# A change to a kernel

A Trainium2 kernel in Tile. Each change is traced through the code before it is run; then its result is given, and at the end why.

## The inputs

From the reference program:

~~~python
D_MODEL = 1024
BATCH = 1
SEQ = 256
DEPTH = 2
HEAD_DIM = 64
A_HEADS = 6
B_HEADS = 5
C_HEADS = 5
MIX_WIDTH = (A_HEADS + B_HEADS + C_HEADS) * HEAD_DIM
DILATED_PATTERNS = ((128, 1), (512, 4), (2048, 16))
MLA_Q_RANK = 256
MLA_KV_RANK = 128
MLA_NOPE_DIM = 64
MLA_ROPE_DIM = 32
MLA_V_DIM = HEAD_DIM
IDX_HEADS = 8
IDX_DIM = 64
IDX_ROPE_DIM = 32
TOPK_MAX = 256
D_FF = 2816
MACARON_WEIGHT = 0.5
N_BUCKETS = 32
MAX_DISTANCE = 128
ROPE_THETA = 10000.0
QBLOCK = 128
RMS_EPS = 1e-6
N_MOD = 9
NEG_INF = -1e30
IN_SPLITS = (A_HEADS * HEAD_DIM, A_HEADS * HEAD_DIM, A_HEADS * HEAD_DIM,
             MLA_Q_RANK, MLA_KV_RANK, MLA_ROPE_DIM,
             C_HEADS * HEAD_DIM, C_HEADS * HEAD_DIM, C_HEADS * HEAD_DIM,
             IDX_HEADS * IDX_DIM, IDX_DIM, IDX_HEADS)
IN_WIDTH = sum(IN_SPLITS)
kernel_name = 'hybrid_dilated_mla_dsa_macaron_adaln'
~~~

The reference program's inputs, by name, type and shape:

~~~text
x: float32 [1, 256, 1024]
c: float32 [1, 1024]
positions: int32 [1, 256]
rel_bias: float32 [32, 11]
ada_w: float32 [2, 1024, 9216]
ada_b: float32 [2, 9216]
norm_ffn1: float32 [2, 1024]
ffn1_w_gu: float32 [2, 1024, 5632]
ffn1_w_down: float32 [2, 2816, 1024]
norm_mix: float32 [2, 1024]
w_in: float32 [2, 1024, 3112]
mla_q_norm: float32 [2, 256]
mla_w_uq: float32 [2, 256, 480]
mla_kv_norm: float32 [2, 128]
mla_w_ukv: float32 [2, 128, 640]
idx_k_norm: float32 [2, 64]
w_out: float32 [2, 1024, 1024]
norm_ffn2: float32 [2, 1024]
ffn2_w_gu: float32 [2, 1024, 5632]
ffn2_w_down: float32 [2, 2816, 1024]
final_norm: float32 [1024]
~~~

## The kernel

This version passes the check below. Parts that the changes do not touch are left out, as marked.

~~~python
from contextlib import ExitStack
import numpy as np
import concourse.bass as bass
import concourse.tile as tile
from concourse import mybir
from concourse._compat import with_exitstack
from concourse.masks import make_identity
F32 = mybir.dt.float32
F32R = mybir.dt.float32r
I32 = mybir.dt.int32
AF = mybir.ActivationFunctionType
ALU = mybir.AluOpType
PSUM = bass.MemoryType.PSUM
DRAM = bass.MemoryType.DRAM
P = 128
DEPTH = 2
D = 1024
KD = D // P
T = 256
NT = T // P
DFF = 2816
NB = DFF // 256
HD = 64
AH, BH, CH = 6, 5, 5
EPS = 1e-6
HP = 400
NEG = -1e30
TOPK = T // 4
IDXH = 8
QA, KA, VA, CQ, CKV, KR, QC, KC, VC, IQ, IK, IW = (
    0, 384, 768, 1152, 1408, 1536, 1568, 1888, 2208, 2528, 3040, 3104)
IN_W = 3112
G1W = 488
SH1, SC1, G1, SH2, SC2, G2, SH3, SC3, G3 = range(9)
MOD_COLS = (SH1, SC1, SH2, SC2, SH3, SC3)
NCOLS = 8 + DEPTH * 24 + DEPTH * len(MOD_COLS) * KD
ROPE_INV = [1.0, 0.5623413324356079, 0.3162277638912201, 0.17782793939113617,
# ... lines 38 to 40 left out
BUCKET_FIRST = [0, 1, 2, 3, 4, 5, 6, 7, 8, 9, 10, 11, 12, 13, 14, 15,
                16, 19, 21, 24, 27, 31, 35, 40, 46, 52, 59, 67, 77, 87, 99, 113]
def ada_unit(l, v, i):
    return ("kc", "ada_w", l, (2 * i, 2 * i + 2), [(v * D, D)])
def gu_unit(name, l, b, side):
    if b == 0:
        return ("kc", name, l, (4 * side, 4 * side + 4), [(0, 256), (DFF, 256)])
    return ("ck", name, l, (0, KD), [(side * DFF + b * 256, 256)])
def dn_unit(name, l, b):
    return ("kc", name, l, (2 * b, 2 * b + 2), [(0, D)])
def win_unit(l, kind, ks, segs):
    return (kind, "w_in", l, ks, segs)
def wo_unit(l, c0, c1):
    return ("rows", "w_out", l, (c0, c1), [(0, D)])
def up_unit(l, part):
    return ("up", part, l, None, None)
def unit_len(u):
    kind, name, l, ks, segs = u
    if kind == "up":
        return 2 * 480 if name == "uq" else 640
    if kind == "rows":
        return 2 * D
    return (ks[1] - ks[0]) * sum(n for _, n in segs)
def unit_data(u, inp):
# ... lines 65 to 67 left out
    if kind == "up":
        return inp["mla_w_ukv"][l].reshape(P, BH, 2, HD).transpose(0, 2, 1, 3).reshape(P, -1)
    w = inp[name][l]
    if kind == "rows":
# ... lines 72 to 78 left out
def g1_units(l):
    segs = [(CQ, 384), (IK, 64), (KR, 32), (IW, 8)]
    return [win_unit(l, "kc", (0, 4), segs), win_unit(l, "kc", (4, 8), segs)]
def g2_units(l):
    return [win_unit(l, "kc", (0, 4), [(IQ, 512)]), win_unit(l, "kc", (4, 8), [(IQ, 512)])]
def c_units(l):
    return [win_unit(l, "ck", (0, 8), [(QC, 256)]), win_unit(l, "ck", (0, 8), [(QC + 256, 256)]),
            win_unit(l, "ck", (0, 8), [(QC + 512, 256)]), win_unit(l, "kc", (0, 8), [(VC + 128, 192)])]
def a_units(l):
    return [win_unit(l, "ck", (0, 8), [(QA + P * j, P), (KA + P * j, P)]) for j in range(3)]
def av_units(l):
    return [win_unit(l, "kc", (0, 4), [(VA, 384)]), win_unit(l, "kc", (4, 8), [(VA, 384)])]
WO_ORDER = [(3, 4), (5, 6), (7, 0), (1, 2)]
class Stream:
    def __init__(self):
        self.units = []
    def add(self, u):
        self.units.append(u)
def spread(n, parts, i):
    return n * (i + 1) // parts - n * i // parts
@with_exitstack
def trunk(ctx, tc, stream, x, cols, rows, positions, rel_bias, ada_b, final_norm, onehot, addc, inv, out, order):
    nc = tc.nc
    V, S, G, PE, SY = nc.vector, nc.scalar, nc.gpsimd, nc.tensor, nc.sync
    cst = ctx.enter_context(tc.tile_pool(name="cst", bufs=1))
    wk = ctx.enter_context(tc.tile_pool(name="wk", bufs=2))
    ps = ctx.enter_context(tc.tile_pool(name="ps", bufs=4, space=PSUM))
    dr = ctx.enter_context(tc.tile_pool(name="dr", bufs=1, space=DRAM))
    off = [0]
    cnt = [0]
    def nm(s):
        cnt[0] += 1
        return f"{s}_{cnt[0]}"
    def load(u, tag="raw"):
        n = unit_len(u)
        if tag == "raw":
            t = wk.tile([P, 2048], F32, tag="raw", name=nm("raw"), bufs=3)
        else:
            t = x4(nm("up"))
        SY.dma_start(t[:, :n], stream[off[0]:off[0] + P * n].rearrange("(p n) -> p n", p=P))
        off[0] += P * n
        order.append(u)
        return t
    def x4(name, dt=F32):
        return wk.tile([P, D], dt, tag="x4", name=name, bufs=9)
    def split(src, big=False):
        n = src.shape[1]
        if big:
            hi, lo = x4(nm("xhi"), F32R), x4(nm("xlo"), F32R)
        else:
            hi = wk.tile([P, 1024], F32R, tag="hi", name=nm("hi"), bufs=6)
            lo = wk.tile([P, 1024], F32R, tag="lo", name=nm("lo"), bufs=6)
        S.copy(hi[:, :n], src)
        V.tensor_sub(lo[:, :n], src, hi[:, :n].bitcast(F32))
        return hi, lo
    def split_unit(t, n, big=False):
        h = n // 2
        return [split(t[:, 0:h], big), split(t[:, h:n], big)]
    def psB():
        return ps.tile([P, 512], F32, tag="B", name=nm("pb"))
    def psA():
        return ps.tile([P, 512], F32, tag="A", name=nm("pa"))
    def mm3(o, a, b, asl, bsl, first, last):
        ah, al = a
        bh, bl = b
        PE.matmul(o, ah[asl], bh[bsl], start=first, stop=False)
        PE.matmul(o, ah[asl], bl[bsl], start=False, stop=False)
        PE.matmul(o, al[asl], bh[bsl], start=False, stop=last)
    h = []
    for t in range(NT):
        ht = cst.tile([P, D], F32, name=f"h{t}")
        h.append(ht)
    colt = cst.tile([P, NCOLS], F32, name="colt")
    SY.dma_start(colt, cols)
    pos_i = cst.tile([P, NT], I32, name="pos_i")
    SY.dma_start(pos_i, positions)
    invt = cst.tile([P, 16], F32, name="invt")
    SY.dma_start(invt, bass.AP(tensor=inv.tensor, offset=inv.offset, ap=[[0, P], [1, 16]]))
    ident = cst.tile([P, P], F32, name="ident")
    make_identity(nc, ident)
    identr = cst.tile([P, P], F32R, name="identr")
    V.tensor_copy(identr, ident)
    ones_f = wk.tile([P, T], F32, tag="sil", name="ones_f")[:, 0:P]
    V.memset(ones_f, 1.0)
    ones_c = cst.tile([P, 1], F32, name="ones_c")
    V.memset(ones_c, 1.0)
    ones_r = cst.tile([P, P], F32R, name="ones_r")
    V.tensor_copy(ones_r, ones_f)
    mhalf = cst.tile([P, 4], F32, name="mhalf")
    V.memset(mhalf, -0.5)
    invn = cst.tile([P, 3], F32, name="invn")
    for i, w in enumerate((256, 128, 64)):
        V.memset(invn[:, i:i + 1], 1.0 / w)
    cond = cst.tile([P, KD], F32, name="cond")
    S.activation(cond, colt[:, 0:8], AF.Silu)
    def rsqrt(dst, src):
        G.tensor_tensor(dst, src, mhalf[:, :src.shape[1]], op=ALU.pow)
    cosf = cst.tile([P, NT, 32], F32, name="cosf")
    sinf = cst.tile([P, NT, 32], F32, name="sinf")
    def rope_tables():
        pos = cst.tile([P, NT], F32, name="pos")
        V.tensor_copy(pos, pos_i)
        a = cst.tile([P, NT, 16], F32, name="rt_a")
        k = cst.tile([P, NT, 16], F32, name="rt_k")
        kh = cst.tile([P, NT, 16], F32, name="rt_kh")
        kl = cst.tile([P, NT, 16], F32, name="rt_kl")
        for t in range(NT):
            V.tensor_scalar(a[:, t], invt, pos[:, t:t + 1], None, op0=ALU.mult)
        magic = 1.5 * 2.0 ** 23
        two_pi = 2.0 * np.pi
        def bits(v, n):
            e = np.floor(np.log2(abs(v)))
            q = 2.0 ** (e - n + 1)
            return float(np.round(v / q) * q)
# ... lines 193 to 196 left out
        V.tensor_scalar(k, k, magic, None, op0=ALU.add)
        V.tensor_scalar(k, k, -magic, None, op0=ALU.add)
        V.tensor_scalar(kh, k, 1.0 / 4096.0, None, op0=ALU.mult)
        V.tensor_scalar(kh, kh, magic, None, op0=ALU.add)
        V.tensor_scalar(kh, kh, -magic, None, op0=ALU.add)
        V.tensor_scalar(kh, kh, 4096.0, None, op0=ALU.mult)
# ... lines 203 to 208 left out
        V.tensor_tensor(kl, a, k, op=ALU.max)
# ... lines 210 to 214 left out
    nbias = AH + CH + 1
    biasm = cst.tile([P, nbias, T], F32, name="biasm")
    def bias_tables():
        rb = cst.tile([32, nbias], F32, name="rb")
        V.memset(rb, 0.0)
        G.dma_start(rb[:, 0:AH + CH], rel_bias)
        oh = wk.tile([P, D], F32, tag="tok", name="oh")
# ... lines 222 to 225 left out
        g = wk.tile([P, D], F32, tag="tok", name="gtab")
        G.dma_start(g[0:nbias, 512:1024], addc)
        V.tensor_add(g[0:nbias, 0:512], p[0:nbias, :], g[0:nbias, 512:1024])
        scr = dr.tile([nbias, 512], F32, name="scr")
        G.dma_start(scr, g[0:nbias, 0:512])
        flip = wk.tile([P, T], F32, tag="sil", name="flip")[:, 0:P]
        G.memset(flip, 0.0)
        G.affine_select(out=flip, in_=flip, compare_op=ALU.not_equal, fill=1.0, base=-(P - 1),
                        pattern=[[1, P]], channel_multiplier=1)
        src = scr[:, :]
        for q in range(nbias // 4):
            s = wk.tile([P, D], F32, tag="tok", name=nm("brev"))
# ... lines 238 to 243 left out
    class Ada:
        def __init__(self, l, v):
            self.l, self.v, self.i = l, v, 0
            self.acc = None
# ... lines 248 to 266 left out
        def finish(self):
            l, v, acc = self.l, self.v, self.acc
            if v in (G1, G2, G3):
                hi, lo = split(acc)
                g = wk.tile([P, D], F32, tag="gate", name=nm("gate"), bufs=1)
# ... lines 272 to 282 left out
            m = wk.tile([P, KD], F32, tag="modc", name=nm("modc"), bufs=8)
# ... lines 284 to 292 left out
    class Jobs:
        def __init__(self, jobs, parts):
            self.q = [Ada(*j) for j in jobs]
            self.n = 4 * len(jobs)
            self.parts, self.i = parts, 0
        def run(self):
            for _ in range(spread(self.n, self.parts, self.i)):
                self.q[0].step()
                if self.q[0].i == 4:
                    self.q.pop(0)
            self.i += 1
    def rstd_of(t, z):
        ss = wk.tile([P, 4], F32, tag="ss", name=nm("ss"), bufs=4)
        for j in range(2):
            js = slice(j * 512, (j + 1) * 512)
            S.activation(z[:, js], h[t][:, js], AF.Square, scale=1.0 / 32.0, accum_out=ss[:, j:j + 1])
        V.scalar_tensor_tensor(ss[:, 2:3], ss[:, 0:1], EPS, ss[:, 1:2], op0=ALU.add, op1=ALU.add)
        rsqrt(ss[:, 3:4], ss[:, 2:3])
        return ss[:, 3:4]
    def norm_a(t, bank=None):
        z = wk.tile([P, D], F32, tag="tok", name=nm("z"))
# ... lines 314 to 326 left out
    def norm_b(t, nT, z, pp, a, sh):
        for j in range(2):
            for c in range(4):
                k = 4 * j + c
                o = z[:, k * P:(k + 1) * P]
                if j == 0:
                    V.tensor_scalar(o, pp[j][:, c * P:(c + 1) * P], a[:, k:k + 1], sh[:, k:k + 1],
                                    op0=ALU.mult, op1=ALU.add)
                else:
                    S.activation(o, pp[j][:, c * P:(c + 1) * P], AF.Identity, bias=sh[:, k:k + 1], scale=a[:, k:k + 1])
            zz = z[:, j * 512:(j + 1) * 512].rearrange("p (c t) -> p c t", c=4)
            hs = nT[0][:, 4 * j:4 * j + 4, t * P:(t + 1) * P]
            S.copy(hs, zz)
            V.tensor_sub(nT[1][:, 4 * j:4 * j + 4, t * P:(t + 1) * P], zz, hs.bitcast(F32))
    def norm(l, vsc, vsh, early=None):
        nT = [wk.tile([P, KD, T], F32R, tag=f"nT{i}", name=nm("nT"), bufs=1) for i in range(2)]
        def one(t):
            with tc.high_priority(offset=HP):
                z, pp = norm_a(t) if early is None else early[t]
                norm_b(t, nT, z, pp, mods[l, vsc], mods[l, vsh])
        return nT, [lambda t=t: one(t) for t in range(NT)]
    def residual(t, j, acc, g):
        z = wk.tile([P, T * 2], F32, tag="rz", name=nm("rz"))
        js = slice(j * 512, (j + 1) * 512)
        with tc.high_priority(offset=HP):
            V.tensor_tensor(z, acc[t][j], g[:, js], op=ALU.mult)
            V.tensor_add(h[t][:, js], h[t][:, js], z)
    def rowacc(acc, t, js_, a, w, first, last):
        ts_ = slice(t * P, (t + 1) * P)
        for x, y in ((0, 0), (0, 1), (1, 0)):
            for j in js_:
                PE.matmul(acc[t][j], a[x][:, ts_], w[y][:, j * 512:(j + 1) * 512],
                          start=first and x + y == 0, stop=last and x == 1)
    def chunk_tile():
        return (wk.tile([P, T], F32R, tag="chh", name=nm("chh"), bufs=6),
                wk.tile([P, T], F32R, tag="chl", name=nm("chl"), bufs=6))
    def ffn(l, wgu, wdn, nT, norm_fns, jobs, gate_v, first=False):
        acc = [[None, None], [None, None]]
        skew = 2
        gu_units_, dn_units_, act = {}, {}, {}
        def get_gu(b):
            if b not in gu_units_:
                gg = split_unit(load(gu_unit(wgu, l, b, 0)), 2048)
                uu = split_unit(load(gu_unit(wgu, l, b, 1)), 2048)
                gu_units_[b] = (gg, uu)
            return gu_units_[b]
        def gu_mm(p, f):
            gg, uu = get_gu(f // 2)
            for w, o in ((gg[f % 2], 0), (uu[f % 2], 256)):
                for k in range(KD):
                    mm3(p[:, o:o + T], w, (nT[0][:, k], nT[1][:, k]), (slice(None), slice(k * P, (k + 1) * P)),
                        slice(None), k == 0, k == KD - 1)
        def gu_rows(t):
            p = psB()
            ws = [w for side in get_gu(0) for w in side]
            for k in range(KD):
                a = [n[:, k, t * P:(t + 1) * P] for n in nT]
                cs = slice((k % 2) * 512, (k % 2 + 1) * 512)
                mm3(p, a, ws[k // 2], slice(None), (slice(None), cs), k == 0, k == KD - 1)
            sil = wk.tile([P, T], F32, tag="sil", name=nm("sil"))
            S.activation(sil, p[:, 0:256], AF.Silu)
            pr = wk.tile([P, T], F32, tag="pr", name=nm("pr"))
            V.tensor_tensor(pr, sil, p[:, 256:512], op=ALU.mult)
            return pr
        def gu_act(p, f):
            sil = wk.tile([P, T], F32, tag="sil", name=nm("sil"))
            S.activation(sil, p[:, 0:256], AF.Silu)
            pr = wk.tile([P, T], F32, tag="pr", name=nm("pr"))
            V.tensor_tensor(pr, sil, p[:, 256:512], op=ALU.mult)
            ch = chunk_tile()
            S.copy(ch[0], pr)
            V.tensor_sub(ch[1], pr, ch[0].bitcast(F32))
            act[f] = ch
        def down(f, t, js_):
            rowacc(acc, t, js_, act[f], dn_units_[f // 2][f % 2], f == 0, f == 2 * NB - 1)
        for t in range(NT):
            norm_fns[t]()
        pr = [gu_rows(t) for t in range(NT)]
        for f in range(2):
            p = psB()
            for t in range(NT):
                PE.transpose(p[:, t * P:(t + 1) * P], pr[t][:, f * P:(f + 1) * P], ident)
            act[f] = chunk_tile()
            S.copy(act[f][0], p[:, 0:T])
            V.tensor_sub(act[f][1], p[:, 0:T], act[f][0].bitcast(F32))
        for b in range(NB):
            get_gu(b)
            for f in (2 * b, 2 * b + 1):
                if b:
                    p = psB()
                    gu_mm(p, f)
                    with tc.high_priority(offset=HP):
                        gu_act(p, f)
            dn_units_[b] = split_unit(load(dn_unit(wdn, l, b)), 2048, b >= NB - skew)
            jobs.run()
            if b == 6 and first:
                bias_tables()
                rope_tables()
            if b == 1:
                for t in range(NT):
                    for j in range(2):
                        acc[t][j] = psA()
            for bd in ([NB - skew - 1] if b == NB - 1 else [b - 1] if 1 <= b < NB - skew else []):
                for f in (2 * bd, 2 * bd + 1):
                    for t in range(NT):
                        down(f, t, range(2))
        for t in range(NT):
            for j in range(2):
                for f in range(2 * (NB - skew), 2 * NB):
                    down(f, t, [j])
                residual(t, j, acc, mods[l, gate_v])
    def rope_inplace(xv, t, g):
        ta = wk.tile([P, T], F32, tag="sil", name=nm("ta"))
        tb = wk.tile([P, T], F32, tag="pr", name=nm("tb"))
        t1 = ta[:, 0:32 * g].rearrange("p (g d) -> p g d", g=g)
        t2 = tb[:, 0:32 * g].rearrange("p (g d) -> p g d", g=g)
        V.tensor_tensor(t1, xv, cosf[:, t, None, :].to_broadcast([P, g, 32]), op=ALU.mult)
        V.tensor_tensor(t2[:, :, 0:16], xv[:, :, 16:32], sinf[:, t, None, 0:16].to_broadcast([P, g, 16]), op=ALU.mult)
        V.tensor_tensor(t2[:, :, 16:32], xv[:, :, 0:16], sinf[:, t, None, 16:32].to_broadcast([P, g, 16]), op=ALU.mult)
        V.tensor_add(xv, t1, t2)
    def mixer(l, nT, norm_fns, jobs):
        sl = slice(None)
        gains = wk.tile([P, 448], F32, tag="gains", name=nm("gains"), bufs=1)
        SY.dma_start(gains, bass.AP(tensor=rows.tensor, offset=rows.offset + l * 448, ap=[[0, P], [1, 448]]))
        def tok_proj(p, t, ws, w0, width):
            k = 0
            nk = sum(n for _, n in ws)
            for w, n in ws:
                for i in range(n):
                    a = (nT[0][:, k, t * P:(t + 1) * P], nT[1][:, k, t * P:(t + 1) * P])
                    wv = w0(i)
                    PE.matmul(p, a[0], w[0][:, wv], start=(k == 0), stop=False)
                    PE.matmul(p, a[0], w[1][:, wv], start=False, stop=False)
                    PE.matmul(p, a[1], w[0][:, wv], start=False, stop=(k == nk - 1))
                    k += 1
        def kc_split(units):
            ws = []
            for u in units:
                n = unit_len(u)
                nk = u[3][1] - u[3][0]
                for w in split_unit(load(u), n):
                    ws.append((w, nk // 2))
            return ws, n // nk
        def tok_full(t, units_ws, width):
            p = psA()
            tok_proj(p[:, 0:width], t, units_ws, lambda i: slice(i * width, (i + 1) * width), width)
            return p
        norm_fns[0]()
        w1, wd1 = kc_split(g1_units(l))
        kn, iw = [], []
        ikr, cqk = [], []
        norm_fns[1]()
        for t in range(NT):
            p = tok_full(t, w1, wd1)
            st = wk.tile([P, 12], F32, tag="st", name=nm("st"), bufs=2)
            cc = wk.tile([P, 488], F32, tag="cc", name=nm("cc"), bufs=2)
            for i, (a, b) in enumerate(((0, 256), (256, 384), (384, 448))):
                S.activation(cc[:, a:b], p[:, a:b], AF.Square, accum_out=st[:, i:i + 1])
            V.tensor_tensor(st[:, 3:6], st[:, 0:3], invn, op=ALU.mult)
            V.tensor_scalar(st[:, 6:9], st[:, 3:6], EPS, None, op0=ALU.add)
            rsqrt(st[:, 9:12], st[:, 6:9])
            for i, (a, b) in enumerate(((0, 256), (256, 384), (384, 448))):
                V.scalar_tensor_tensor(cc[:, a:b], p[:, a:b], st[:, 9 + i:10 + i], gains[:, a:b],
                                       op0=ALU.mult, op1=ALU.mult)
            S.copy(cc[:, 448:480], p[:, 448:480])
            S.activation(cc[:, 480:488], p[:, 480:488], AF.Copy, scale=float(IDXH ** -0.5 * HD ** -0.5))
            rope_inplace(bass.AP(tensor=cc.tensor, offset=cc[:, 384:385].offset, ap=[cc[:, 384:385].ap[0], [64, 2], [1, 32]]), t, 2)
            cqk.append(cc)
            rep = wk.tile([P, T], F32, tag="sil", name=nm("rep"))[:, 0:P].rearrange("p (a b) -> p a b", a=2)
            V.tensor_copy(rep, cc[:, None, 384:448].to_broadcast([P, 2, HD]))
            ikr.append(rep)
        w2, wd2 = kc_split(g2_units(l))
        tok = []
        for t in range(NT):
            tk = wk.tile([P, D], F32, tag="tok", name=nm("iqq"))
            p = tok_full(t, w2, wd2)
            S.copy(tk[:, 0:512], p)
            rope_inplace(tk[:, 0:512].rearrange("p (g d) -> p g d", g=8)[:, :, 0:32], t, 8)
            tok.append(tk)
        uq = load(up_unit(l, "uq"), "acc")
        ukv = load(up_unit(l, "ukv"), "acc")
        c4 = x4(nm("cT"))
        cT = c4[:, 0:768].rearrange("p (c t) -> p c t", c=3)
        ikT = c4[:, 768:1024]
        for t in range(NT):
            ts_ = slice(t * P, (t + 1) * P)
            p = psB()
            for i in range(3):
                PE.transpose(p[:, i * P:(i + 1) * P], cqk[t][:, i * P:(i + 1) * P], ident)
            PE.transpose(p[:, 384:512], ikr[t].rearrange("p a b -> p (a b)"), ident)
            S.copy(cT[:, :, ts_], p[:, 0:384].rearrange("p (c t) -> p c t", c=3))
            V.tensor_copy(ikT[:, ts_], p[:, 384:512])
        iqT = x4(nm("iqT")).rearrange("p (c t) -> p c t", c=4)
        for t in range(NT):
            p = psB()
            for i in range(4):
                PE.transpose(p[:, i * P:(i + 1) * P], tok[t][:, i * P:(i + 1) * P], ident)
            S.copy(iqT[:, :, t * P:(t + 1) * P], p.rearrange("p (c t) -> p c t", c=4))
        work = wk.tile([P, 384], F32, tag="work", name=nm("work"), bufs=1)
        msk = wk.tile([P, 384], F32R, tag="msk", name=nm("msk"), bufs=1)
        causal = biasm[:, nbias - 1, :]
        for hh in range(IDXH):
            hs = slice((hh % 2) * 64, (hh % 2) * 64 + 64)
            p = psB()
            PE.matmul(p[:, 0:128], iqT[hs, hh // 2, 0:128], ikT[hs, 0:128], start=True, stop=True)
            PE.matmul(p[:, 128:384], iqT[hs, hh // 2, 128:256], ikT[hs, 0:256], start=True, stop=True)
            rel = wk.tile([P, 384], F32, tag="neg", name=nm("rel"), bufs=2)
            S.activation(rel, p[:, 0:384], AF.Relu)
            for t, (a, b) in enumerate(((0, 128), (128, 384))):
                other = causal[:, 128:256] if t == 0 else causal
                V.scalar_tensor_tensor(work[:, a:b], rel[:, a:b], cqk[t][:, 480 + hh:481 + hh],
                                       other if hh == 0 else work[:, a:b], op0=ALU.mult, op1=ALU.add)
        m8 = wk.tile([P, 2, 8], F32, tag="m8", name=nm("m8"), bufs=1)
        for r in range(TOPK // 8):
            for t, (a, b) in enumerate(((0, 128), (128, 384))):
                V.max(m8[:, t], work[:, a:b])
                V.match_replace(work[:, a:b], m8[:, t], work[:, a:b], -3.4e38)
        V.tensor_scalar(msk, work, -3.2e38, -(2.0 ** 100), op0=ALU.is_gt, op1=ALU.mult)
        ktok, vB = [], x4(nm("vB"))[:, 0:768].rearrange("p (t c) -> p t c", t=NT)
        for t in range(NT):
            ts_ = slice(t * P, (t + 1) * P)
            p = psA()
            for i in range(2):
                PE.matmul(p[:, 0:480], cT[:, i, ts_], uq[:, i * 480:(i + 1) * 480], start=(i == 0), stop=(i == 1))
            S.activation(tok[t][:, 512:992], p[:, 0:480], AF.Copy, scale=float(96 ** -0.5))
            rope_inplace(tok[t][:, 512:992].rearrange("p (g d) -> p g d", g=BH)[:, :, 64:96], t, BH)
            kt = wk.tile([P, 480], F32, tag="ktok", name=nm("ktok"), bufs=2)
            ktv = kt.rearrange("p (g d) -> p g d", g=BH)
            p = psA()
            PE.matmul(p[:, 0:320], cT[:, 2, ts_], ukv[:, 0:320], start=True, stop=True)
            S.copy(ktv[:, :, 0:64], p[:, 0:320].rearrange("p (g d) -> p g d", g=BH))
            p = psA()
            PE.matmul(p[:, 0:320], cT[:, 2, ts_], ukv[:, 320:640], start=True, stop=True)
            S.copy(vB[:, t, 0:320], p[:, 0:320])
            V.tensor_copy(ktv[:, :, 64:96], cqk[t][:, None, 448:480].to_broadcast([P, BH, 32]))
            ktok.append(kt)
        def wchunk(p, w, c0):
            for k in range(KD):
                mm3(p[:, c0:c0 + 256], w, (nT[0][:, k], nT[1][:, k]), (sl, slice(k * P, (k + 1) * P)), sl,
                    k == 0, k == KD - 1)
        def qk_tiles():
            return [c for n in ("q", "k") for x in [x4(nm(n))] for c in (x[:, 0:256], x[:, 256:512], x[:, 512:768])]
        cu = c_units(l)
        cw = []
        for u in cu[:3]:
            cw += split_unit(load(u), 2048)
        qkC = qk_tiles()
        for i in range(5):
            p = psA()
            wchunk(p, cw[i], 0)
            if i < 2:
                S.activation(qkC[i], p[:, 0:256], AF.Copy, scale=0.125)
                continue
            for half in range(2):
                src = p[half * 64:half * 64 + 64, 0:256]
                s = 2 * i + half
                if s < CH:
                    S.activation(qkC[s // 2][(s % 2) * 64:(s % 2) * 64 + 64, :], src, AF.Copy, scale=0.125)
                else:
                    j = s - CH
                    V.tensor_copy(qkC[3 + j // 2][(j % 2) * 64:(j % 2) * 64 + 64, :], src)
        cv = [(w, 4) for w in split_unit(load(cu[3]), 8 * 192)]
        vC = x4(nm("vC"))[:, 0:768].rearrange("p (t c) -> p t c", t=NT)
        for t in range(NT):
            p = psA()
            tok_proj(p[:, 0:128], t, [(cw[5], 8)], lambda i: slice(i * 128, (i + 1) * 128), 128)
            tok_proj(p[:, 128:320], t, cv, lambda i: slice(i * 192, (i + 1) * 192), 192)
            S.copy(vC[:, t, 0:320], p[:, 0:320])
        otok = []
        def head(qT, kT, v, hv, bias, use_mask, hout):
            p = psB()
            PE.matmul(p[:, 0:128], qT[:, 0:128], kT[:, 0:128], start=True, stop=not use_mask)
            if use_mask:
                PE.matmul(p[:, 0:128], identr, msk[:, 0:128], start=False, stop=True)
            PE.matmul(p[:, 128:384], qT[:, 128:256], kT[:, 0:256], start=True, stop=not use_mask)
            if use_mask:
                PE.matmul(p[:, 128:384], identr, msk[:, 128:384], start=False, stop=True)
            neg = wk.tile([P, 384], F32, tag="neg", name=nm("neg"), bufs=2)
            sm = wk.tile([P, 6], F32, tag="sm", name=nm("sm"), bufs=4)
            for t, (a, b) in enumerate(((0, 128), (128, 384))):
                V.tensor_tensor_reduce(out=neg[:, a:b], in0=p[:, a:b], in1=bias[:, 128:256] if t == 0 else bias,
                                       op0=ALU.add, op1=ALU.min, scale=-1.0, scalar=3.0e38, accum_out=sm[:, t:t + 1])
            pe = wk.tile([P, 384], F32, tag="pe", name=nm("pe"), bufs=2)
            for t, (a, b) in enumerate(((0, 128), (128, 384))):
                S.activation(pe[:, a:b], neg[:, a:b], AF.Exp, bias=sm[:, t:t + 1], scale=-1.0,
                             accum_out=sm[:, 2 + t:3 + t])
            V.reciprocal(sm[:, 4:6], sm[:, 2:4])
            pt = psB()
            for i in range(3):
                PE.transpose(pt[:, i * P:(i + 1) * P], pe[:, i * P:(i + 1) * P], ident)
            pT = wk.tile([P, 384], F32, tag="pT", name=nm("pT"), bufs=2)
            if hout % 2:
                S.copy(pT, pt[:, 0:384])
            else:
                V.tensor_copy(pT, pt[:, 0:384])
            hv = slice(hv * HD, (hv + 1) * HD)
            PE.matmul(p[:, 384:448], pT[:, 0:128], v[:, 0, hv], start=True, stop=True)
            PE.matmul(p[:, 448:512], pT[:, 128:256], v[:, 0, hv], start=True, stop=False)
            PE.matmul(p[:, 448:512], pT[:, 256:384], v[:, 1, hv], start=False, stop=True)
            if not otok:
                for t in range(NT):
                    otok.append(wk.tile([P, D], F32, tag="tok", name=nm("otok")))
            for t in range(NT):
                V.tensor_scalar(otok[t][:, hout * HD:(hout + 1) * HD], p[:, 384 + t * HD:448 + t * HD],
                                sm[:, 4 + t:5 + t], None, op0=ALU.mult)
        qkB = []
        for hh in range(BH):
            p = psB()
            for t in range(NT):
                PE.transpose(p[0:96, t * P:(t + 1) * P], tok[t][:, 512 + hh * 96:512 + (hh + 1) * 96], ident)
                PE.transpose(p[0:96, 256 + t * P:256 + (t + 1) * P], ktok[t][:, hh * 96:(hh + 1) * 96], ident)
            qk = wk.tile([96, 512], F32, tag="qkB", name=nm("qkB"), bufs=3)
            S.copy(qk, p[0:96, :])
            qkB.append(qk)
        au = a_units(l)
        qkA = qk_tiles()
        def a_chunk(j):
            w = split_unit(load(au[j]), 2048)
            if j < 2:
                jobs.run()
            p = psA()
            wchunk(p, w[0], 0)
            wchunk(p, w[1], 256)
            S.activation(qkA[j], p[:, 0:256], AF.Copy, scale=0.125)
            V.tensor_copy(qkA[3 + j], p[:, 256:512])
        def headB(i):
            head(qkB[i][:, 0:256], qkB[i][:, 256:512], vB, i, causal, False, AH + i)
        def headC(i):
            hs = slice((i % 2) * 64, (i % 2) * 64 + 64)
            head(qkC[i // 2][hs, :], qkC[3 + i // 2][hs, :], vC, i, biasm[:, AH + i, :], True, AH + BH + i)
        def headA(i):
            hs = slice((i % 2) * 64, (i % 2) * 64 + 64)
            head(qkA[i // 2][hs, :], qkA[3 + i // 2][hs, :], vA, i, biasm[:, i, :], False, i)
        a_chunk(0)
        headB(0)
        headB(1)
        a_chunk(1)
        headB(2)
        headB(3)
        a_chunk(2)
        headB(4)
        headC(0)
        av, wda = kc_split(av_units(l))
        vA = x4(nm("vA"))[:, 0:768].rearrange("p (t c) -> p t c", t=NT)
        for t in range(NT):
            p = tok_full(t, av, wda)
            S.copy(vA[:, t, :], p[:, 0:384])
        for i in range(1, CH):
            headC(i)
        acc = [[psA() for _ in range(2)] for _ in range(NT)]
        seq = [c for pr in WO_ORDER for c in pr]
        oT, wo = {}, {}
        def prep(ci):
            c = seq[ci]
            if ci % 2 == 0:
                u = wo_unit(l, *WO_ORDER[ci // 2])
                wo[ci], wo[ci + 1] = split_unit(load(u), 2048, ci == 6)
            p = psB()
            for t in range(NT):
                PE.transpose(p[:, t * P:(t + 1) * P], otok[t][:, c * P:(c + 1) * P], ident)
            chn = chunk_tile()
            S.copy(chn[0], p[:, 0:256])
            V.tensor_sub(chn[1], p[:, 0:256], chn[0].bitcast(F32))
            oT[ci] = chn
        def wout(ci, t, js_):
            rowacc(acc, t, js_, oT[ci], wo[ci], ci == 0, ci == 7)
        for ci in range(5):
            headA(ci)
            prep(ci)
            for t in range(NT):
                wout(ci, t, range(2))
        headA(5)
        for ci in range(5, 8):
            prep(ci)
        for t in range(NT):
            for j in range(2):
                for ci in (5, 6, 7):
                    wout(ci, t, [j])
                residual(t, j, acc, mods[l, G2])
    start = Jobs([(0, SC1), (0, SH1)], 2)
    start.run()
    for t in range(NT):
        SY.dma_start(h[t], x[t * P:(t + 1) * P, :])
    early = [norm_a(t, psA) for t in range(NT)]
    start.run()
    plan = {(0, 1): [(0, G1), (0, SC2), (0, SH2), (0, SC3)], (0, 2): [(0, SH3), (0, G2)],
            (0, 3): [(0, G3), (1, SC1), (1, SH1), (1, SC2), (1, SH2)],
            (1, 1): [(1, G1), (1, SC3), (1, SH3)], (1, 2): [(1, G2)], (1, 3): [(1, G3)]}
    for l in range(DEPTH):
# ... lines 716 to 721 left out
        ffn(l, "ffn2_w_gu", "ffn2_w_down", nT, fns, Jobs(plan[l, 3], NB), G3)
    fn = x4("fn")
    SY.dma_start(fn, bass.AP(tensor=final_norm.tensor, offset=final_norm.offset, ap=[[0, P], [1, D]]))
    for t in range(NT):
        z = wk.tile([P, D], F32, tag="tok", name=nm("fz"))
        r = rstd_of(t, z)
        for j in range(2):
            js = slice(j * 512, (j + 1) * 512)
            V.scalar_tensor_tensor(z[:, js], h[t][:, js], r, fn[:, js], op0=ALU.mult, op1=ALU.mult)
            SY.dma_start(out[t * P:(t + 1) * P, js], z[:, js])
def shape_tables():
    i = np.arange(512)
    d = 255 - i
    bucket = np.searchsorted(np.asarray(BUCKET_FIRST), np.maximum(d, 0), side="right") - 1
    onehot = ((bucket[None, :] == np.arange(32)[:, None]) & (d >= 0)[None, :]).astype(np.float32)
    cnt = (d >= 0) * ((d <= 128).astype(int) + (d % 4 == 0) + (d % 16 == 0))
    la = np.where(cnt > 0, np.log(np.maximum(cnt, 1)), NEG).astype(np.float32)
    lc = np.where(d >= 0, 0.0, NEG).astype(np.float32)
    return onehot, np.stack([la] * AH + [lc] * (CH + 1))
def build(order, arrays, out_shape):
    import concourse.bacc as bacc
    nc = bacc.Bacc("TRN2", target_bir_lowering=False, num_devices=1)
    aps = {n: nc.dram_tensor(f"in_{n}_dram", s, mybir.dt.from_np(np.dtype(t)), kind="ExternalInput").ap()
           for n, (s, t) in arrays.items()}
    o = nc.dram_tensor("out_0_dram", out_shape, F32, kind="ExternalOutput").ap()
    with tile.TileContext(nc, schedule_with_timeline_sim=True) as tc:
        trunk(tc, aps["stream"], aps["x"], aps["cols"], aps["rows"], aps["positions"], aps["rel_bias"],
              aps["ada_b"], aps["final_norm"], aps["onehot"], aps["addc"], aps["inv"], o, order)
    return nc
_STREAM_LEN = DEPTH * (D * 9 * D + 2 * (D * 2 * DFF + DFF * D) + D * IN_W + D * D + 256 * 480 + 128 * 640)
# ... lines 752 to 782 left out
~~~

## The check

Each version is built for the chip and then run in the instruction-level simulator with its race detector on. The run must end, and the outputs must be finite and agree with the reference within bounds. A version can fail by a data race, a semaphore race, a deadlock, NaN or inf, wrong values, a read of memory that it has not written, or a refusal by the build. The simulator fills memory that was never written with NaN and refuses most reads of bytes that still belong to an earlier tile. Tile gives a tile its slot at its first write; tiles of one tag take their slots in the order in which the code first writes them, while other ready work may be reordered; a deadlock over slots is found when the kernel is built.

## Change 1, to the kernel above

~~~diff
--- before.py
+++ after.py
@@ -88,7 +88,7 @@
     return [win_unit(l, "ck", (0, 8), [(QA + P * j, P), (KA + P * j, P)]) for j in range(3)]
 def av_units(l):
     return [win_unit(l, "kc", (0, 4), [(VA, 384)]), win_unit(l, "kc", (4, 8), [(VA, 384)])]
-WO_ORDER = [(3, 4), (5, 6), (7, 0), (1, 2)]
+WO_ORDER = [(0, 1), (2, 3), (4, 5), (6, 7)]
 class Stream:
     def __init__(self):
         self.units = []
@@ -435,15 +435,20 @@
                 for f in range(2 * (NB - skew), 2 * NB):
                     down(f, t, [j])
                 residual(t, j, acc, mods[l, gate_v])
-    def rope_inplace(xv, t, g):
-        ta = wk.tile([P, T], F32, tag="sil", name=nm("ta"))
-        tb = wk.tile([P, T], F32, tag="pr", name=nm("tb"))
+    def rope_inplace(xv, t, g, eng=None):
+        E = eng or V
+        if eng is None:
+            ta = wk.tile([P, T], F32, tag="sil", name=nm("ta"))
+            tb = wk.tile([P, T], F32, tag="pr", name=nm("tb"))
+        else:
+            ta = wk.tile([P, 384], F32, tag="pe", name=nm("tab"))
+            tb = ta[:, 192:384]
         t1 = ta[:, 0:32 * g].rearrange("p (g d) -> p g d", g=g)
         t2 = tb[:, 0:32 * g].rearrange("p (g d) -> p g d", g=g)
-        V.tensor_tensor(t1, xv, cosf[:, t, None, :].to_broadcast([P, g, 32]), op=ALU.mult)
-        V.tensor_tensor(t2[:, :, 0:16], xv[:, :, 16:32], sinf[:, t, None, 0:16].to_broadcast([P, g, 16]), op=ALU.mult)
-        V.tensor_tensor(t2[:, :, 16:32], xv[:, :, 0:16], sinf[:, t, None, 16:32].to_broadcast([P, g, 16]), op=ALU.mult)
-        V.tensor_add(xv, t1, t2)
+        E.tensor_tensor(t1, xv, cosf[:, t, None, :].to_broadcast([P, g, 32]), op=ALU.mult)
+        E.tensor_tensor(t2[:, :, 0:16], xv[:, :, 16:32], sinf[:, t, None, 0:16].to_broadcast([P, g, 16]), op=ALU.mult)
+        E.tensor_tensor(t2[:, :, 16:32], xv[:, :, 0:16], sinf[:, t, None, 16:32].to_broadcast([P, g, 16]), op=ALU.mult)
+        E.tensor_tensor(xv, t1, t2, op=ALU.add)
     def mixer(l, nT, norm_fns, jobs):
         sl = slice(None)
         gains = wk.tile([P, 448], F32, tag="gains", name=nm("gains"), bufs=1)
@@ -522,26 +527,28 @@
             for i in range(4):
                 PE.transpose(p[:, i * P:(i + 1) * P], tok[t][:, i * P:(i + 1) * P], ident)
             S.copy(iqT[:, :, t * P:(t + 1) * P], p.rearrange("p (c t) -> p c t", c=4))
+        causal = biasm[:, nbias - 1, :]
         work = wk.tile([P, 384], F32, tag="work", name=nm("work"), bufs=1)
         msk = wk.tile([P, 384], F32R, tag="msk", name=nm("msk"), bufs=1)
-        causal = biasm[:, nbias - 1, :]
-        for hh in range(IDXH):
-            hs = slice((hh % 2) * 64, (hh % 2) * 64 + 64)
-            p = psB()
-            PE.matmul(p[:, 0:128], iqT[hs, hh // 2, 0:128], ikT[hs, 0:128], start=True, stop=True)
-            PE.matmul(p[:, 128:384], iqT[hs, hh // 2, 128:256], ikT[hs, 0:256], start=True, stop=True)
-            rel = wk.tile([P, 384], F32, tag="neg", name=nm("rel"), bufs=2)
-            S.activation(rel, p[:, 0:384], AF.Relu)
-            for t, (a, b) in enumerate(((0, 128), (128, 384))):
-                other = causal[:, 128:256] if t == 0 else causal
-                V.scalar_tensor_tensor(work[:, a:b], rel[:, a:b], cqk[t][:, 480 + hh:481 + hh],
-                                       other if hh == 0 else work[:, a:b], op0=ALU.mult, op1=ALU.add)
-        m8 = wk.tile([P, 2, 8], F32, tag="m8", name=nm("m8"), bufs=1)
-        for r in range(TOPK // 8):
-            for t, (a, b) in enumerate(((0, 128), (128, 384))):
-                V.max(m8[:, t], work[:, a:b])
-                V.match_replace(work[:, a:b], m8[:, t], work[:, a:b], -3.4e38)
-        V.tensor_scalar(msk, work, -3.2e38, -(2.0 ** 100), op0=ALU.is_gt, op1=ALU.mult)
+        def index_scores():
+            for hh in range(IDXH):
+                hs = slice((hh % 2) * 64, (hh % 2) * 64 + 64)
+                p = psB()
+                PE.matmul(p[:, 0:128], iqT[hs, hh // 2, 0:128], ikT[hs, 0:128], start=True, stop=True)
+                PE.matmul(p[:, 128:384], iqT[hs, hh // 2, 128:256], ikT[hs, 0:256], start=True, stop=True)
+                rel = wk.tile([P, 384], F32, tag="neg", name=nm("rel"), bufs=2)
+                S.activation(rel, p[:, 0:384], AF.Relu)
+                for t, (a, b) in enumerate(((0, 128), (128, 384))):
+                    other = causal[:, 128:256] if t == 0 else causal
+                    V.scalar_tensor_tensor(work[:, a:b], rel[:, a:b], cqk[t][:, 480 + hh:481 + hh],
+                                           other if hh == 0 else work[:, a:b], op0=ALU.mult, op1=ALU.add)
+            m8 = wk.tile([P, 2, 8], F32, tag="m8", name=nm("m8"), bufs=1)
+            for r in range(TOPK // 8):
+                for t, (a, b) in enumerate(((0, 128), (128, 384))):
+                    V.max(m8[:, t], work[:, a:b])
+                    V.match_replace(work[:, a:b], m8[:, t], work[:, a:b], -3.4e38)
+            V.tensor_scalar(msk, work, -3.2e38, -(2.0 ** 100), op0=ALU.is_gt, op1=ALU.mult)
+        kt2 = x4(nm("ktok"))
         ktok, vB = [], x4(nm("vB"))[:, 0:768].rearrange("p (t c) -> p t c", t=NT)
         for t in range(NT):
             ts_ = slice(t * P, (t + 1) * P)
@@ -549,8 +556,8 @@
             for i in range(2):
                 PE.matmul(p[:, 0:480], cT[:, i, ts_], uq[:, i * 480:(i + 1) * 480], start=(i == 0), stop=(i == 1))
             S.activation(tok[t][:, 512:992], p[:, 0:480], AF.Copy, scale=float(96 ** -0.5))
-            rope_inplace(tok[t][:, 512:992].rearrange("p (g d) -> p g d", g=BH)[:, :, 64:96], t, BH)
-            kt = wk.tile([P, 480], F32, tag="ktok", name=nm("ktok"), bufs=2)
+            rope_inplace(tok[t][:, 512:992].rearrange("p (g d) -> p g d", g=BH)[:, :, 64:96], t, BH, G)
+            kt = kt2[:, t * 480:(t + 1) * 480]
             ktv = kt.rearrange("p (g d) -> p g d", g=BH)
             p = psA()
             PE.matmul(p[:, 0:320], cT[:, 2, ts_], ukv[:, 0:320], start=True, stop=True)
@@ -558,7 +565,7 @@
             p = psA()
             PE.matmul(p[:, 0:320], cT[:, 2, ts_], ukv[:, 320:640], start=True, stop=True)
             S.copy(vB[:, t, 0:320], p[:, 0:320])
-            V.tensor_copy(ktv[:, :, 64:96], cqk[t][:, None, 448:480].to_broadcast([P, BH, 32]))
+            G.tensor_copy(ktv[:, :, 64:96], cqk[t][:, None, 448:480].to_broadcast([P, BH, 32]))
             ktok.append(kt)
         def wchunk(p, w, c0):
             for k in range(KD):
@@ -568,15 +575,15 @@
             return [c for n in ("q", "k") for x in [x4(nm(n))] for c in (x[:, 0:256], x[:, 256:512], x[:, 512:768])]
         cu = c_units(l)
         cw = []
-        for u in cu[:3]:
-            cw += split_unit(load(u), 2048)
         qkC = qk_tiles()
-        for i in range(5):
+        def c_chunk(i):
+            if i % 2 == 0:
+                cw.extend(split_unit(load(cu[i // 2]), 2048))
             p = psA()
             wchunk(p, cw[i], 0)
             if i < 2:
                 S.activation(qkC[i], p[:, 0:256], AF.Copy, scale=0.125)
-                continue
+                return
             for half in range(2):
                 src = p[half * 64:half * 64 + 64, 0:256]
                 s = 2 * i + half
@@ -584,16 +591,16 @@
                     S.activation(qkC[s // 2][(s % 2) * 64:(s % 2) * 64 + 64, :], src, AF.Copy, scale=0.125)
                 else:
                     j = s - CH
-                    V.tensor_copy(qkC[3 + j // 2][(j % 2) * 64:(j % 2) * 64 + 64, :], src)
-        cv = [(w, 4) for w in split_unit(load(cu[3]), 8 * 192)]
-        vC = x4(nm("vC"))[:, 0:768].rearrange("p (t c) -> p t c", t=NT)
-        for t in range(NT):
-            p = psA()
-            tok_proj(p[:, 0:128], t, [(cw[5], 8)], lambda i: slice(i * 128, (i + 1) * 128), 128)
-            tok_proj(p[:, 128:320], t, cv, lambda i: slice(i * 192, (i + 1) * 192), 192)
-            S.copy(vC[:, t, 0:320], p[:, 0:320])
+                    S.copy(qkC[3 + j // 2][(j % 2) * 64:(j % 2) * 64 + 64, :], src)
+        def c_values():
+            cv = [(w, 4) for w in split_unit(load(cu[3]), 8 * 192)]
+            for t in range(NT):
+                p = psA()
+                tok_proj(p[:, 0:128], t, [(cw[5], 8)], lambda i: slice(i * 128, (i + 1) * 128), 128)
+                tok_proj(p[:, 128:320], t, cv, lambda i: slice(i * 192, (i + 1) * 192), 192)
+                S.copy(vC[:, t, 0:320], p[:, 0:320])
         otok = []
-        def head(qT, kT, v, hv, bias, use_mask, hout):
+        def head(qT, kT, v, hv, bias, use_mask, hout, ptbank=psB):
             p = psB()
             PE.matmul(p[:, 0:128], qT[:, 0:128], kT[:, 0:128], start=True, stop=not use_mask)
             if use_mask:
@@ -611,14 +618,11 @@
                 S.activation(pe[:, a:b], neg[:, a:b], AF.Exp, bias=sm[:, t:t + 1], scale=-1.0,
                              accum_out=sm[:, 2 + t:3 + t])
             V.reciprocal(sm[:, 4:6], sm[:, 2:4])
-            pt = psB()
+            pt = ptbank()
             for i in range(3):
                 PE.transpose(pt[:, i * P:(i + 1) * P], pe[:, i * P:(i + 1) * P], ident)
             pT = wk.tile([P, 384], F32, tag="pT", name=nm("pT"), bufs=2)
-            if hout % 2:
-                S.copy(pT, pt[:, 0:384])
-            else:
-                V.tensor_copy(pT, pt[:, 0:384])
+            S.copy(pT, pt[:, 0:384])
             hv = slice(hv * HD, (hv + 1) * HD)
             PE.matmul(p[:, 384:448], pT[:, 0:128], v[:, 0, hv], start=True, stop=True)
             PE.matmul(p[:, 448:512], pT[:, 128:256], v[:, 0, hv], start=True, stop=False)
@@ -629,51 +633,33 @@
             for t in range(NT):
                 V.tensor_scalar(otok[t][:, hout * HD:(hout + 1) * HD], p[:, 384 + t * HD:448 + t * HD],
                                 sm[:, 4 + t:5 + t], None, op0=ALU.mult)
-        qkB = []
-        for hh in range(BH):
+        qkB = {}
+        def qk_headB(hh):
             p = psB()
             for t in range(NT):
                 PE.transpose(p[0:96, t * P:(t + 1) * P], tok[t][:, 512 + hh * 96:512 + (hh + 1) * 96], ident)
                 PE.transpose(p[0:96, 256 + t * P:256 + (t + 1) * P], ktok[t][:, hh * 96:(hh + 1) * 96], ident)
-            qk = wk.tile([96, 512], F32, tag="qkB", name=nm("qkB"), bufs=3)
+            qk = wk.tile([96, 512], F32, tag="qkB", name=nm("qkB"), bufs=5)
             S.copy(qk, p[0:96, :])
-            qkB.append(qk)
+            qkB[hh] = qk
         au = a_units(l)
         qkA = qk_tiles()
         def a_chunk(j):
             w = split_unit(load(au[j]), 2048)
-            if j < 2:
-                jobs.run()
             p = psA()
             wchunk(p, w[0], 0)
             wchunk(p, w[1], 256)
             S.activation(qkA[j], p[:, 0:256], AF.Copy, scale=0.125)
-            V.tensor_copy(qkA[3 + j], p[:, 256:512])
+            S.copy(qkA[3 + j], p[:, 256:512])
         def headB(i):
-            head(qkB[i][:, 0:256], qkB[i][:, 256:512], vB, i, causal, False, AH + i)
+            head(qkB[i][:, 0:256], qkB[i][:, 256:512], vB, i, causal, False, AH + i, psA)
         def headC(i):
             hs = slice((i % 2) * 64, (i % 2) * 64 + 64)
             head(qkC[i // 2][hs, :], qkC[3 + i // 2][hs, :], vC, i, biasm[:, AH + i, :], True, AH + BH + i)
         def headA(i):
             hs = slice((i % 2) * 64, (i % 2) * 64 + 64)
-            head(qkA[i // 2][hs, :], qkA[3 + i // 2][hs, :], vA, i, biasm[:, i, :], False, i)
-        a_chunk(0)
-        headB(0)
-        headB(1)
-        a_chunk(1)
-        headB(2)
-        headB(3)
-        a_chunk(2)
-        headB(4)
-        headC(0)
-        av, wda = kc_split(av_units(l))
-        vA = x4(nm("vA"))[:, 0:768].rearrange("p (t c) -> p t c", t=NT)
-        for t in range(NT):
-            p = tok_full(t, av, wda)
-            S.copy(vA[:, t, :], p[:, 0:384])
-        for i in range(1, CH):
-            headC(i)
-        acc = [[psA() for _ in range(2)] for _ in range(NT)]
+            head(qkA[i // 2][hs, :], qkA[3 + i // 2][hs, :], vA, i, biasm[:, i, :], False, i, psA)
+        acc = [[None, None], [None, None]]
         seq = [c for pr in WO_ORDER for c in pr]
         oT, wo = {}, {}
         def prep(ci):
@@ -690,12 +676,37 @@
             oT[ci] = chn
         def wout(ci, t, js_):
             rowacc(acc, t, js_, oT[ci], wo[ci], ci == 0, ci == 7)
-        for ci in range(5):
-            headA(ci)
+        for i in range(BH):
+            qk_headB(i)
+        a_chunk(0)
+        for i in range(BH):
+            headB(i)
+            if i == 1:
+                a_chunk(1)
+            if i == 3:
+                a_chunk(2)
+        index_scores()
+        av, wda = kc_split(av_units(l))
+        vA = x4(nm("vA"))[:, 0:768].rearrange("p (t c) -> p t c", t=NT)
+        for t in range(NT):
+            p = tok_full(t, av, wda)
+            S.copy(vA[:, t, :], p[:, 0:384])
+        for i in range(AH):
+            headA(i)
+            if i < 5:
+                c_chunk(i)
+            if i < 2:
+                jobs.run()
+        vC = x4(nm("vC"))[:, 0:768].rearrange("p (t c) -> p t c", t=NT)
+        c_values()
+        for t in range(NT):
+            for j in range(2):
+                acc[t][j] = psA()
+        for ci in range(CH):
+            headC(ci)
             prep(ci)
             for t in range(NT):
                 wout(ci, t, range(2))
-        headA(5)
         for ci in range(5, 8):
             prep(ci)
         for t in range(NT):
~~~

### Trace

1. The hunks in order.
- `WO_ORDER`: the `w_out` chunk order becomes 0 to 7; touches `seq`, `prep`, `otok` columns.
- `rope_inplace`: optional engine; scratch from tag `pe`, `tb = ta[:, 192:384]`.
- `index_scores`: the indexer becomes a function; tags `B`, `neg`, `work`, `msk`, `m8`. New `kt2` on tag `x4` (bufs=9).
- B projections: rope and the `ktv` copy move to GpSimd; tag `ktok` goes.
- `c_chunk`, `c_values`: C weights are loaded lazily on `raw`, `hi`, `lo`; copies move to ScalarE.
- `head`: `pt` may come from tag `A`; the `pT` copy is always on ScalarE.
- `qk_headB`: `qkB` bufs 3 to 5. `a_chunk` loses `jobs.run()`.
- New order: B heads, indexer, A heads with C chunks, C heads with `prep` and `wout`.

2. GpSimd operands. `xv` lies in `tok[t]`; `cosf`, `sinf`, `ta`, `cqk` and `kt2` are SBUF too, so the ban on PSUM for GpSimd in the Trainium skill (PSUM — Partial Sum Buffer) is not touched. With g = 5, `t1` is columns 0:160 and `t2` is 192:352 of a 384-wide tile: disjoint and inside. Each instruction reads and writes the same partition range, 0 to 127, so no Q7 core reads another core's partitions. `tab` names tag `pe` without `bufs`; the pool default is 2, equal to the `bufs=2` in `head`. Both `tab` tiles are last read by the add, well before the first `pe`.

3. `kt2`. t = 0 takes 0:480, t = 1 takes 480:960, within 1024. Columns 0:64 of each group come from `S.copy`, 64:96 from `G.tensor_copy`, so all 96 that `qk_headB` transposes are written.

4. Does `prep(ci)` read `otok` columns before a head writes them? Chunk c holds heads 2c and 2c+1. A heads are 0 to 5, B heads 6 to 10, C heads 11 to 15. ci = 0 to 4 need heads 0 to 9, all written before the C loop. Chunks 5, 6, 7 need heads 10 to 15, and `prep(5..7)` follows `headC(4)`. `wo[ci], wo[ci + 1]` follow the same `WO_ORDER` pair. `unit_data` is partly left out; `load` appends each unit to `order` as it is called.

5. Tag `tok`, 2 slots. `iqq` 0 and 1 hold both. Their readers are the `iqT` transposes, the rope and the five `qk_headB` calls. `otok` is first written in `headB(0)`, after all five. With `qkB` at bufs=5 no `qk_headB` waits on a head, so both slots free.

6. Tag `x4`, 9 slots, in order of first write: `uq` 1, `ukv` 2, `c4` 3, `iqT` 4, `kt2` 5, `vB` 6. `qkC` is created earlier than `qkA` but first written later. `a_chunk(0)` writes A-q 7 and A-k 8. By then `uq` and `ukv` are dead; `kt2` dies after `qk_headB(4)`, `vB` after `headB(4)`, `c4` and `iqT` after `index_scores`. Then `vA` 9, C-q in `c_chunk(0)`, C-k in `c_chunk(2)`: five live. `jobs.run()` twice may add tiles; `step` and `finish` are left out. `vC` makes six at most; the three A tiles die after `headA(5)`, and the big split at ci = 6 adds four to at most three. The earlier order held `vB`, two `qkC`, `vC` and two `qkA` together, so the peak has not risen. Dead tiles are read only by instructions earlier in the code, so no wait closes a cycle.

7. Tag `A`, 4 banks. In `headB` and `headA`, `pt` is written by three transposes and freed by `S.copy(pT, pt[:, 0:384])`. `a_chunk`, `c_chunk`, `tok_full` and `c_values` tiles are each evacuated at once. The four `acc` tiles then take all four banks until `residual`. Does anything inside the C loop ask for `A`? `headC` passes no `ptbank`, so the default `psB` holds; `prep` uses `psB()`. `psB` is defined before `head`, so the default binds. Both `jobs.run()` calls come before `acc` is first written. `rowacc` reads `acc[t][j]` after the assignment loop has filled it.

8. Tag `B`. A C head holds `p` and `pt`, then `prep` one more; each frees through readers that need no later `B` tile. `index_scores` takes eight in turn, each freed by its Relu.

9. Tags `hi` and `lo`, 6 slots each, two per unit. Order: `au0`, `au1`, `au2`, `av` (four), `cu0` after `headA(0)`, job splits, `cu1` after `headA(2)`, `cu2` after `headA(4)`, `cu3`. `cw[1]` is read in `c_chunk(1)`; `cw[5]` lives until `c_values`, beside two `cv` halves: three live. `c_chunk(i)` for i = 0, 2, 4 loads `cu[0]`, `cu[1]`, `cu[2]`, so `cw` has six entries when `c_values` reads `cw[5]`. During the jobs only `cw[1]` is held across a call, which leaves five slots.

10. `qkC` coverage. i = 0, 1 write q chunks 0, 1. i = 2: s = 4 goes to `qkC[2][0:64]`; s = 5, j = 0 to `qkC[3][0:64]`. i = 3: j = 1 to `qkC[3][64:128]`, j = 2 to `qkC[4][0:64]`. i = 4: j = 3 to `qkC[4][64:128]`, j = 4 to `qkC[5][0:64]`. `headC(4)` reads `qkC[2][0:64]` and `qkC[5][0:64]`, both written. The k copies shift partitions (PSUM 64:128 to SBUF 0:64 and back), now on ScalarE. Each operand takes its partitions from its own dim 0 and start address, per the Trainium skill (SBUF — State Buffer), with 64 channels on both sides. Whether ScalarE has a further limit on differing start partitions, the Trainium skill does not say; this stays open.

11. Moved reads. `index_scores` reads `cqk[t][:, 480 + hh:481 + hh]` later; tag `cc` has 2 slots and no new tile until the next layer. `msk` is written there and first read in `headC(0)`. `vA` and `vC` are bound before `headA` and `c_values` run. `jobs.run()` is still called twice and the gate is finished before `residual`.

12. Space. Per partition `qkB` grows by 2 × 2048 = 4096 bytes; tag `ktok` gives back 2 × 1920 = 3840. The net is +256 bytes. The total cannot be formed, since pool tiles sit in lines left out.

13. Weighing. No fault is certain. Slots on `tok`, `x4`, `A` and `hi`/`lo` close without a cycle, and every moved read follows its writer. The riskiest new access is `pt` on tag `A` against the four `acc` banks, closed by `headC` keeping the default `ptbank=psB`. The remaining risks are build refusals: the partition-shifting ScalarE copy, the broadcast operands on GpSimd, and 256 more bytes in a full SBUF. The forecast is a pass.

Verdict before the run: it passes the check (chance of passing: 66 in 100).

### Result

The version passed the check.

## Why change 1 passed

A near version deadlocked:

~~~text
DeadlockException: Deadlock detected!
Tile otok_441_2653 (needed by I-2655, InstTensorScalarPtr from kernel.py::633) is waiting for a slot of tag 'tok' of pool 'wk' (bufs=2); all of that tag's slots are held by iqq_394_2426, iqq_398_2459.
Tile pb_479_2866 (needed by I-2867, InstMatmult from kernel.py::639) is waiting for a slot of tag 'B' of pool 'ps' (bufs=4); all of that tag's slots are held by pb_435_2633, pb_445_2664, pb_459_2754, pb_467_2783.
Tile raw_533_3129 (needed by I-3130, InstDMACopy from kernel.py::118) is waiting for a slot of tag 'raw' of pool 'wk' (bufs=3); all of that tag's slots are held by raw_530_3117, raw_531_3121, raw_532_3125.
[cut]
~~~

From that version to this one:

~~~diff
--- before.py
+++ after.py
@@ -549,4 +549,5 @@
                     V.match_replace(work[:, a:b], m8[:, t], work[:, a:b], -3.4e38)
             V.tensor_scalar(msk, work, -3.2e38, -(2.0 ** 100), op0=ALU.is_gt, op1=ALU.mult)
+        kt2 = x4(nm("ktok"))
         ktok, vB = [], x4(nm("vB"))[:, 0:768].rearrange("p (t c) -> p t c", t=NT)
         for t in range(NT):
@@ -557,5 +558,5 @@
             S.activation(tok[t][:, 512:992], p[:, 0:480], AF.Copy, scale=float(96 ** -0.5))
             rope_inplace(tok[t][:, 512:992].rearrange("p (g d) -> p g d", g=BH)[:, :, 64:96], t, BH, G)
-            kt = wk.tile([P, 480], F32, tag="ktok", name=nm("ktok"), bufs=2)
+            kt = kt2[:, t * 480:(t + 1) * 480]
             ktv = kt.rearrange("p (g d) -> p g d", g=BH)
             p = psA()
@@ -639,5 +640,5 @@
                 PE.transpose(p[0:96, t * P:(t + 1) * P], tok[t][:, 512 + hh * 96:512 + (hh + 1) * 96], ident)
                 PE.transpose(p[0:96, 256 + t * P:256 + (t + 1) * P], ktok[t][:, hh * 96:(hh + 1) * 96], ident)
-            qk = wk.tile([96, 512], F32, tag="qkB", name=nm("qkB"), bufs=3)
+            qk = wk.tile([96, 512], F32, tag="qkB", name=nm("qkB"), bufs=5)
             S.copy(qk, p[0:96, :])
             qkB[hh] = qk
@@ -676,7 +677,8 @@
         def wout(ci, t, js_):
             rowacc(acc, t, js_, oT[ci], wo[ci], ci == 0, ci == 7)
+        for i in range(BH):
+            qk_headB(i)
         a_chunk(0)
         for i in range(BH):
-            qk_headB(i)
             headB(i)
             if i == 1:
~~~

The tight place is tag `tok`, which has 2 slots, both held by the `iqq` tiles. Their last readers are the transposes of `tok[t][:, 512 + hh * 96:512 + (hh + 1) * 96]` in `qk_headB`. `otok` needs those slots in `headB(0)`, while that head still holds its `p` on tag `B`. The rule comes from the check and the message: tiles of one tag are first written in code order, and a slot frees only after its tile's last reader.

The loop `for i in range(BH): qk_headB(i)` ahead of `a_chunk(0)` keeps this right. All five calls get their `B` banks before any head does, so both `iqq` tiles can be released. The original kernel had the same order.

The near version called `qk_headB(i)` just before `headB(i)`. There `otok_441_2653` waits for `tok`, so no head can read out its `p`. Counting the `nm` numbers, `pb_435`, `pb_445`, `pb_459` and `pb_467` are the `p` tiles of heads 0 to 3, which fill all 4 banks. `pb_479` is the tile of `qk_headB(4)`, the last reader of the `iqq` tiles, so the cycle closes. The wait on `raw` is likely downstream of it. The pass is a simulator result; the chip is not run.

The trace in hindsight. One clause of step 8 is false, though the verdict does not hang on it: it says that each `B` tile around a C head "frees through readers that need no later `B` tile". The `p` of a C head is last read by the `otok` writes, which follow the matmuls on `pT`, and `pT` is copied from `pt`, a later `B` tile. No cycle comes of it, because `pt` is the next `B` tile after `p` in code order and frees at `S.copy(pT, pt[:, 0:384])`. Step 5 decided it: `otok` is first written "after all five" `qk_headB` calls. It did not spell out the link through the 4 `B` banks, and step 8 counted `B` for C heads, `prep` and the indexer but not for the B heads. Step 13 ranked `pt` on tag `A` riskiest; the near run points to `tok` against `B`.

The result settles three doubts for the build and simulator: the partition-shifting ScalarE copy, the broadcast operands on GpSimd, and the net 256 bytes (4096 − 3840). Steps 4, 6, 7, 9 and 11 rested partly on left-out lines (`unit_data`, `step`, `finish`).

To carry over. When a change reorders producers and consumers, take each tile that reuses a full tag (here `otok` on `tok`) and find the last reader of the tiles it replaces. Then count whether that reader can still get its PSUM bank while earlier work holds banks waiting for the new tile.
